# A change to a kernel

A Trainium2 kernel in raw Bass. Each change is traced through the code before it is run; then its result is given, and at the end why.

## The inputs

From the reference program:

~~~python
D_MODEL = 1024
BATCH = 1
SEQ = 1024
DEPTH = 2
CHUNK = 64
Q_BLOCK = 128
RMS_EPS = 1e-6
N_BUCKETS = 32
MAX_DISTANCE = 128
A_HEADS = 4
A_HEAD_DIM = 64
A_V_DIM = 2 * A_HEAD_DIM
A_WIDTH = A_HEADS * A_V_DIM
B_HEADS = 8
B_HEAD_DIM = 64
B_WIDTH = B_HEADS * B_HEAD_DIM
IDX_HEADS = 8
IDX_DIM = 64
TOPK_MAX = 256
BIAS_HEADS = A_HEADS + B_HEADS
L0_WIDTH = A_WIDTH + B_WIDTH
L0_SIZES = (A_HEADS * 2 * A_HEAD_DIM, A_HEADS * 2 * A_HEAD_DIM, A_WIDTH,
            B_WIDTH, B_HEAD_DIM, B_HEAD_DIM,
            IDX_HEADS * IDX_DIM, IDX_DIM, IDX_HEADS,
            L0_WIDTH)
L0_COLS = sum(L0_SIZES)
C_HEADS = 16
C_NOPE = 64
C_ROPE = 32
C_V = 64
Q_LORA = 384
KV_LORA = 256
C_WIDTH = C_HEADS * C_V
ROPE_THETA = 10000.0
L1_SIZES = (Q_LORA, KV_LORA, C_ROPE, C_WIDTH)
L1_COLS = sum(L1_SIZES)
N_EVEN = (DEPTH + 1) // 2
N_ODD = DEPTH // 2
DEPTH_2 = 1
HEAD_DIM = 64
MIX_WIDTH = D_MODEL
ATTN_WIDTH = MIX_WIDTH // 2
FOURIER_WIDTH = MIX_WIDTH - ATTN_WIDTH
Q_PER_KV = 4
def setup_inputs(seed=0):
    out = dict(first_inputs(seed))
    for name, value in second_inputs(seed + 1).items():
        if name != "x":
            out[name + "_2"] = value
    return out
def setup_inputs(seed=0):
    import zlib
    import numpy as np
    out = dict(_drawn_inputs(seed))
    spreads = {}
    factors = {'e_norm': 3.543,
     'e_lam_k1': 5.14,
     'e_lam_q2': 5.408,
     'e_subln': 7.591,
     'o_norm': 8.0,
     'o_q_norm': 8.0,
     'o_kv_norm': 8.0,
     'final_norm': 2.769,
     'rel_bias_2': 4.604,
     'b_ada_2': 3.554,
     'norm_mix_g_2': 8.0,
     'norm_ffn_g_2': 8.0,
     'b_fourier_2': 8.0,
     'q_norm_g_2': 8.0,
     'k_norm_g_2': 8.0,
     'sink_2': 8.0}
    for name, (base, spread) in spreads.items():
        noise = np.random.default_rng([zlib.crc32(name.encode()), seed]).standard_normal(out[name].shape)
        drawn = base * np.exp(spread * noise) if base else spread * noise
        out[name] = __import__('jax').numpy.asarray(drawn.astype(out[name].dtype))
    for name, factor in factors.items():
        out[name] = (out[name] * factor).astype(out[name].dtype)
    return out
~~~

## The kernel

This version passes the check below. Parts that the changes do not touch are left out, as marked.

~~~python
import math
from contextlib import ExitStack
import numpy as np
import concourse.bass as bass
from concourse import mybir
F32 = mybir.dt.float32
F32R = mybir.dt.float32r
I32 = mybir.dt.int32
U32 = mybir.dt.uint32
BF16 = mybir.dt.bfloat16
ALU = mybir.AluOpType
ACT = mybir.ActivationFunctionType
AX = mybir.AxisListType
P = 128
SEQ = 1024
D = 1024
NB = SEQ // P
# ... lines 18 to 29 left out
W_HEADS, W_KV, W_DIM = 8, 2, 64
EXPERTS, CAP, FF = 16, 128, 1024
REL_LEN, REL_ZERO = 512, 255
class Core:
    def __init__(self, nc, ctx):
        self.nc, self.ctx = nc, ctx
        self.scope = ctx
        self.taken = []
    def sb(self, name, shape, dtype=F32):
        return self.scope.enter_context(self.nc.sbuf_tensor(name, shape, dtype))
    def sem(self, name):
        self.taken.append(self.nc.alloc_semaphore(name=name))
        return self.taken[-1]
# ... lines 43 to 52 left out
class Chain:
    def __init__(self, core, name):
        self.sem, self.n, self.eng = core.sem(name), 0, None
    def note(self, ins):
        self.n += 1
        ins.then_inc(self.sem, 1)
    def wait(self):
        self.eng.wait_ge(self.sem, self.n)
    def __call__(self, ins):
        self.note(ins)
# ... lines 63 to 68 stand in the diff
        self.tab1 = k.sb("tab1", [32, 12])
        self.tab2 = k.sb("tab2", [32, 8])
        self.far = k.sb("tab_far", [12, 1])
        self.lamd = k.sb("lamd", [P, 4])
# ... lines 73 to 75 left out
    def load(self, e):
        a, in_ = self.a, self.in_
        e.dma_start(self.t.ident[:], a["c_ident"]).then_inc(in_, 16)
# ... lines 79 to 86 left out
        nc, ps = self.nc, self.t.ps
# ... lines 88 to 90 left out
    def dve_rows(self, e):
        nc, link, ps, rows_ = self.nc, self.link, self.t.ps, self.t.bias_rows
        link.eng = e
        e.wait_ge(self.pe_, 2)
        link(nc.vector.tensor_copy(self.far[:], ps[0:12, 4, 0:1]))
        nc.vector.tensor_scalar(rows_[0:12, :], ps[0:12, 4, :], self.far[:], 8.0, ALU.subtract, ALU.mult).then_inc(self.ready, 1)
# ... lines 97 to 115 left out
    def __init__(self, k, tag, t, src, gain, hT, ndim=D, keep=None, banks=range(4), xbuf=None, junk=None):
        self.nc, self.t, self.src, self.gain, self.hT, self.ndim = k.nc, t, src, gain, hT, ndim
        self.keep, self.banks = keep, banks
        self.kc = ndim // P
        per = min(4, self.kc)
# ... lines 121 to 159 left out
        for _ in self.dve_steps(e):
# ... lines 161 to 191 left out
class SummedNorm:
    BANKS, NG = 4, 2
    def __init__(self, k, tag, t, src, gain, split, whole, xbuf, last, early, mod=None, twice=False, gain_ahead=None):
        self.early, self.ahead = early, gain_ahead
        self.nc, self.t, self.src, self.gain, self.split, self.whole = k.nc, t, src, gain, split, whole
# ... lines 197 to 202 left out
        self.g_in, self.eps_set, self.sums = k.sem(f"{tag}_gin"), k.sem(f"{tag}_eps"), k.sem(f"{tag}_sums")
# ... lines 204 to 219 left out
    def act_roots(self, e):
        e.wait_ge(self.eps_set, 1)
        self.nc.scalar.activation(self.warm[:], self.eps[:], ACT.Sqrt)
        for i in range(2 if self.twice else 1):
            e.wait_ge(self.sums, i + 1)
            self.nc.scalar.activation(self.stat[:, 0, :], self.stat[:, 2, :] if i else self.t.sums[:, 0, 0:NB], ACT.Sqrt,
                                      bias=self.eps[:], scale=1.0 / D).then_inc(self.root, 1)
    def dve_roots(self, e):
# ... lines 228 to 234 left out
        V.tensor_tensor(part(0, self.last), part(0, self.last), part(0, NB), ALU.add).then_inc(self.sums, 1)
# ... lines 236 to 238 left out
        else:
            link(V.reciprocal(first, stat[:, 0, :]))
            link(V.tensor_tensor(stat[:, 2, :], first, first, ALU.mult))
            V.tensor_tensor(stat[:, 2, :], stat[:, 2, :], second, ALU.mult).then_inc(self.sums, 1)
# ... lines 243 to 266 left out
    def dve_move(self, e, b):
        V, t, dst = self.nc.vector, self.t, self.whole[b % 2]
        for i in range(self.NG):
            g, c = b * self.NG + i, 4 * i
            bank = g % self.BANKS
# ... lines 272 to 280 left out
    def act_high(self, e, b):
        e.wait_ge(self.moved, (b + 1) * self.NG)
        self.nc.scalar.activation(self.split[0][:, :, b * P:(b + 1) * P], self.whole[b % 2], ACT.Copy).then_inc(self.highs, 1)
# ... lines 284 to 287 left out
class RowSums:
    def __init__(self, k, tag, t, junk, x=None, gain=None, gain_in=None):
        self.nc, self.t, self.junk, self.x, self.gain, self.gain_in = k.nc, t, junk, x, gain, gain_in
        self.squared, self.weighted = k.sem(f"{tag}_rows_squared"), k.sem(f"{tag}_rows_weighted")
    def square(self, out, rows, i, col):
        return self.nc.scalar.activation(out, rows, ACT.Square, accum_out=self.t.sums[:, i, col:col + 1])
    def act(self, e, at, m, i):
        y, col = at.y[m % 2][:], at.order[m]
        if self.gain is None:
            e.wait_ge(at.y_done, m + 1)
            self.square(self.junk[0], y, 0, col).then_inc(self.squared, 1)
        elif i == 0:
            e.wait_ge(self.weighted, m + 1)
            self.square(y, y, 0, col).then_inc(self.squared, 1)
        else:
            e.wait_ge(self.squared, 2 * m + 1)
            self.square(y, self.x(m), 1, col).then_inc(self.squared, 1)
    def act_half(self, e, at, i):
        m, c = NB - 1, slice(512 * i, 512 * i + 512)
        col = NB if i else at.order[m]
        if self.gain is None:
            e.wait_ge(self.squared, m)
        e.wait_ge(*at.ended(i))
        self.square(self.junk[0][:, c], at.y[m % 2][:, c], 0, col)
        if self.gain is not None:
            e.wait_ge(self.weighted, m + i + 1)
            self.square(self.junk[1][:, c], self.x(m)[:, c], 1, col)
    def dve(self, e, at, m):
        if self.gain is not None:
            e.wait_ge(self.gain_in, 16)
            e.wait_ge(at.y_done, m + 1)
            self.nc.vector.tensor_tensor(self.x(m), at.y[m % 2][:], self.gain, ALU.mult).then_inc(self.weighted, 1)
    def dve_half(self, e, at, i):
        m, c = NB - 1, slice(512 * i, 512 * i + 512)
        if self.gain is not None:
            e.wait_ge(*at.ended(i))
            self.nc.vector.tensor_tensor(self.x(m)[:, c], at.y[m % 2][:, c], self.gain[:, c], ALU.mult).then_inc(self.weighted, 1)
# ... lines 325 to 333 left out
class Projection:
# ... lines 335 to 350 left out
    def load(self, e, i):
# ... lines 352 to 354 left out
        for c, ap in self.strips[i].loads:
            e.dma_start(self.w[slot][:, :, c:c + ap.shape[1]], rows(ap)).then_inc(self.w_in[slot], 16)
    def sp(self, e, after=(), before=None):
# ... lines 358 to 385 left out
    def pe_group(self, e, i, j):
        nc, hT = self.k.nc, self.hT
        s, w, g = self.strips[i], self.w[self.slot[i]], self.turn[i, j]
        bank = self.banks[g % len(self.banks)]
# ... lines 390 to 427 left out
class FirstWeights:
    def __init__(self, k, tag, w, rooms, gain):
        self.w, self.rooms, self.came = w, rooms, k.lasting_sems(f"{tag}_first_in", 2)
        self.gain, self.gain_in = gain, k.lasting_sems(f"{tag}_gain_in", 1)[0]
    def load_gain(self, e, of):
        e.dma_start(self.gain[:], of).then_inc(self.gain_in, 16)
    def load(self, e, half):
        e.dma_start(self.rooms[half], rows(self.w)[:, half * KD // 2:(half + 1) * KD // 2, :]).then_inc(self.came[half], 16)
class SplitProjection(Projection):
# ... lines 437 to 446 left out
    def load_half(self, e, i, half):
        n, (_, ap) = self.strips[i].n, self.strips[i].loads[0]
        if i > (self.first is not None):
            e.wait_ge(self.lows, 2 * i - 1 + half)
        e.dma_start(self.raw[half][:, :, 0:n], rows(ap)[:, half * KD // 2:(half + 1) * KD // 2, :]).then_inc(self.raw_in[half], 16)
# ... lines 452 to 528 left out
    def pe_group(self, e, i, j):
        s, g, slot = self.strips[i], self.turn[i, j], self.slot[i]
        bank = self.banks[g % len(self.banks)]
# ... lines 532 to 534 left out
        for c in range(KD):
            if c % (KD // 2) == 0:
                e.wait_ge(self.lows, 2 * i + c // (KD // 2) + 1)
            if s.kind == "T":
                half, col = s.at(j)
                out, wide, tokens = self.t.ps[:, bank, :], slice(col * P, col * P + P), slice(half * 512, (half + 1) * 512)
            else:
                out, wide, tokens = self.t.ps[:, bank, 0:s.n], slice(0, s.n), slice(j * P, (j + 1) * P)
            wh, wl = self.w[slot][:, c, wide], self.low[slot][:, c, wide]
            xh, xl = (x[:, c, tokens] for x in self.norm.split)
# ... lines 545 to 568 left out
class GateTurnedSpill:
# ... lines 570 to 575 left out
    def put(self, strip):
        def put(e, at, ps):
# ... lines 578 to 582 left out
            return self.nc.scalar.nop()
# ... lines 584 to 597 left out
    def __init__(self, block, maps, values, chunk=None, joined=False, out=None, after=None):
        self.block, self.maps, self.values, self.chunk, self.joined = block, maps, values, chunk, joined
        self.out, self.after = out, after
        self.width = maps[0].width
        self.nk = self.width // P
        self.groups = [(c, min(4, self.nk - c)) for c in range(0, self.nk, 4)]
        self.sides = (0,) if joined else (0, 1)
class Turn:
    def __init__(self, n, engine, moved, slot, used):
# ... lines 607 to 617 stand in the diff
        width = max(u.width for u in pairs)
        self.p = tiles.get("p") or [sb(f"{tag}_p{i}", [P, width]) for i in range(4)]
        self.pT = [sb(f"{tag}_pT{i}", [P, 4 * P]) for i in range(4)]
        self.mixT = tiles.get("mixT") or [sb(f"{tag}_mixT{i}", [P, self.per, P]) for i in range(2)]
        self.stat = sb(f"{tag}_stat", [P, 6, 8])
        self.y = tiles.get("y") or [sb(f"{tag}_y{i}", [P, D]) for i in range(2)]
# ... lines 624 to 626 left out
        self.over = tiles.get("over") or [sb(f"{tag}_over{i}", [P, P]) for i in range(2)]
# ... lines 628 to 634 left out
        if heads:
            self.normed = sem(f"{tag}_normed")
            self.mix = [sb(f"{tag}_mix{i}", [P, heads * P]) for i in range(2)]
# ... lines 638 to 641 left out
        for u, pair in enumerate(pairs):
# ... lines 643 to 649 left out
            if heads and u % self.per == heads + 2:
# ... lines 651 to 654 left out
            if rows and u >= 2 * self.per and u % self.per == rows.TURN:
# ... lines 656 to 660 left out
            elif rows and u >= 2 * self.per and u % self.per == rows.TURN + 1:
# ... lines 662 to 672 left out
    def S(self, u, side):
        if self.pairs[u].width > 512:
            return self.t.ps[:, 2 * side:2 * side + 2, :].rearrange("p b n -> p (b n)")
        return self.t.ps[:, 2 * side + u % 2, :]
    def steps(self):
        U = len(self.pairs)
# ... lines 679 to 687 left out
    def pe_scores(self, e, *heads):
        nc = self.k.nc
        todo = []
        for u, side in heads:
# ... lines 692 to 698 left out
        for c, side, u in sorted(todo):
            pair = self.pairs[u]
# ... lines 701 to 704 left out
    def pe_turn(self, e, u, g):
        nc, pair = self.k.nc, self.pairs[u]
        c, n = pair.groups[g]
        for side in pair.sides:
# ... lines 709 to 714 left out
            for j in range(n):
                last = nc.tensor.transpose(self.t.ps[:, x.bank, j * P:(j + 1) * P],
                                           self.p[2 * (u % 2) + side][:, (c + j) * P:(c + j + 1) * P], self.t.ident[:])
            last.then_inc(self.turned, 1)
    def pe_sum(self, e, u):
        nc, pair = self.k.nc, self.pairs[u]
        if u:
            e.wait_ge(self.mixed, u)
        if self.aside:
            self.aside(e, u)
        if not pair.joined:
            e.wait_ge(self.inverse, self.inverse_by[u])
            nc.tensor.transpose(self.t.ps[:, 6, P:2 * P], self.over[u % 2][:], self.t.ident[:])
# ... lines 728 to 741 left out
    def chunk_ready(self, e, n, c):
        if c < self.heads:
            e.wait_ge(self.moved["dve"], self.turns[self.per * n + self.heads + 2, "mix"].moved)
        else:
            e.wait_ge(self.mixed, self.per * n + max(0, c - (KD - self.per)) + 1)
    def pe_pieces(self, e, pieces):
        nc, t = self.k.nc, self.t
        for n, h, c in pieces:
# ... lines 750 to 756 left out
            if self.split:
                last = self.split.pe(e, n, h, c)
# ... lines 759 to 765 left out
    def pe(self, e):
        for far, nxt, cur in self.steps():
            groups = len(self.pairs[cur].groups) if cur is not None else 0
            first = [(far, 0)] if far is not None else []
            second = [(nxt, 1)] if nxt is not None else []
            if self.tiled and far in (0, 1):
# ... lines 772 to 777 stand in the diff
                self.pe_scores(e, *(second + first if self.tiled else second))
            if groups > 1:
                self.pe_turn(e, cur, 1)
            if cur is not None:
                self.pe_turn_mix(e, cur)
                if self.rows:
                    self.rows.pe(e, self, cur)
# ... lines 785 to 790 stand in the diff
            self.rows.pe_end(e, self)
        else:
            self.pe_pieces(e, self.last_pieces())
    def pe_turn_mix(self, e, u):
        if (u, "mix") not in self.turns:
# ... lines 796 to 800 left out
        for c in range(self.heads):
            last = self.k.nc.tensor.transpose(self.t.ps[:, x.bank, c * P:(c + 1) * P], self.mix[n % 2][:, c * P:(c + 1) * P],
                                              self.t.ident[:])
        last.then_inc(self.turned, 1)
    def dve_move_mix(self, e, u):
# ... lines 806 to 809 left out
        if n == 0:
            e.wait_ge(self.gained, 1)
        e.wait_ge(self.turned, x.n + 1)
        flat = lambda ap: ap[:, 0:self.heads, :].rearrange("p c n -> p (c n)")
        self.k.nc.vector.scalar_tensor_tensor(flat(self.mixT[n % 2]), self.t.ps[:, x.bank, 0:self.heads * P], self.gain[:],
                                              flat(self.gate), ALU.mult, ALU.mult).then_inc(self.moved["dve"], 1)
    def move(self, e, engine, u, g):
        pair = self.pairs[u]
        n = pair.groups[g][1] * P
        for side in pair.sides:
# ... lines 820 to 825 left out
            dst, src = self.pT[x.slot][:, 0:n], self.t.ps[:, x.bank, 0:n]
# ... lines 827 to 830 left out
    def act_exp(self, e, u, side):
        nc, pair, v = self.k.nc, self.pairs[u], 2 * u + side
# ... lines 833 to 850 left out
    def act(self, e):
        self.k.nc.scalar.activation(self.warm[:], self.t.ident[:, 0:1], ACT.Exp)
        for _, nxt, cur in self.steps():
# ... lines 854 to 857 left out
            if cur is not None:
                for g in range(len(self.pairs[cur].groups)):
                    self.move(e, "act", cur, g)
                if self.rows:
                    self.rows.act(e, self, cur)
                if self.split:
                    self.split.act(e, self, cur)
# ... lines 865 to 880 left out
    def dve_top(self, e, u, side):
# ... lines 882 to 885 left out
        S, top, far = self.S(u, side), st[:, 0, s], None
# ... lines 887 to 899 left out
        else:
            if m.adds[0][0] and m.sink is None:
                far = st[:, 4, s]
                link.note(nc.vector.reduce_max(far, S[:, 0:m.adds[0][0]], AX.X))
            link(add_max(*m.adds[0]))
        if far is not None:
            nc.vector.tensor_scalar(st[:, 1, s], top, far, -self.scale, ALU.max, ALU.mult).then_inc(self.topped, 1)
# ... lines 907 to 934 left out
    def dve_out(self, e, u):
# ... lines 936 to 939 left out
        if u % self.per == 0:
            if n >= 2:
                e.wait_ge(self.made, 2 * (n - 1))
                if self.heads:
                    e.wait_ge(self.turned, self.turns[u - 2 * self.per + self.heads + 2, "mix"].n + 1)
# ... lines 945 to 960 left out
        for far, nxt, cur in self.steps():
# ... lines 962 to 982 left out
    def load_gate(self, e, n, half, gateT_d):
        if n:
            if half == 0 and self.heads:
                e.wait_ge(self.moved["dve"], self.turns[self.per * (n - 1) + self.heads + 2, "mix"].moved)
# ... lines 987 to 989 left out
        e.dma_start(self.gate[:, c, :], gateT_d[self.order[n], :, c, :]).then_inc(self.gate_in[half], 16)
# ... lines 991 to 1013 left out
class OutSplit:
# ... lines 1015 to 1019 left out
        scope = k.scope
# ... lines 1021 to 1024 left out
        k.scope = scope
# ... lines 1026 to 1030 left out
    def load(self, e, w):
        for i in range(2):
            e.dma_start(self.raw[:, 2 * i:2 * i + 2, :], rows(w)[:, self.FIRST + 2 * i:self.FIRST + 2 * i + 2, :]).then_inc(self.raw_in[i], 16)
# ... lines 1034 to 1077 left out
class RowLogits:
    TURN, COL, CONST = 2, 384, 256
    def __init__(self, k, a, t, gain, y):
        self.nc, self.t, self.a, self.gain, self.y = k.nc, t, a, gain, y
# ... lines 1082 to 1084 left out
        scope = k.scope
# ... lines 1086 to 1088 left out
        k.scope = scope
# ... lines 1090 to 1098 left out
    def load(self, e):
        e.dma_start(self.wr[:], rows(self.a["w_router_2"][0])).then_inc(self.g_in, 16)
# ... lines 1101 to 1128 left out
    def pe(self, e, at, u):
        b = u // at.per - 2
        if b >= 0 and u % at.per == self.TURN:
            e.wait_ge(at.y_done, b + 1)
            for i in range(2):
# ... lines 1134 to 1136 left out
                self.turn(x.bank, self.y[b], i).then_inc(at.turned, 1)
# ... lines 1138 to 1156 left out
    def pe_end(self, e, at):
        last = at.last_pieces()
        at.pe_pieces(e, last[:KD])
        e.wait_ge(at.exped, 2 * len(at.pairs))
# ... lines 1161 to 1167 left out
        e.wait_ge(at.mixed, len(at.pairs))
# ... lines 1169 to 1182 left out
    def act(self, e, at, u):
        b = u // at.per - 2
        if b >= 0 and u % at.per == self.TURN:
            if b >= 2:
                e.wait_ge(at.turned, at.turns[u - 2 * at.per + 1, "part"].n + 1)
            for i in range(2):
                x = at.turns[u, "row", i]
                e.wait_ge(at.turned, x.n + 1)
                self.nc.scalar.activation(*self.moved(b, x.bank, i), ACT.Copy).then_inc(at.moved["act"], 1)
            self.square(e, b).then_inc(self.squared, 1)
        elif b >= 0 and u % at.per == self.TURN + 1:
# ... lines 1194 to 1197 left out
            self.nc.scalar.activation(self.parts[b % 2][:], self.t.ps[:, x.bank, 0:P], ACT.Copy).then_inc(at.moved["act"], 1)
    def act_end(self, e, at):
        e.wait_ge(at.turned, at.turns[len(at.pairs) - 1, "part"].n + 1)
# ... lines 1201 to 1226 left out
def layer0(k, a, t):
    with ExitStack() as persist:
        k.scope = persist
# ... lines 1230 to 1233 left out
        k.scope = persist
# ... lines 1235 to 1242 left out
        with ExitStack() as proj:
            k.scope = proj
            gate = layer0_project(k, a, t, early, qaT, kaT, va, qbT, kb, vw, sel, bias)
# ... lines 1246 to 1298 left out
        self.nc, self.t, self.src, self.gain, self.x = k.nc, t, src, gain, room.x
        self.gains, self.junk = room.relu[0][:], room.turned[:]
        self.split = [k.sb(f"l0_hT{part}", [P, KD, SEQ], F32R) for part in "hl"]
# ... lines 1302 to 1359 left out
class SplitStrips:
    BANKS = range(4, 8)
# ... lines 1362 to 1373 left out
    def load_own(self, e, i):
        e.dma_start(self.own[i], rows(self.strips[i].loads[0][1])).then_inc(self.own_in, 16)
# ... lines 1376 to 1402 left out
    def pe_group(self, e, i, j):
        nc, s, g = self.k.nc, self.strips[i], self.turn[i, j]
        bank = self.BANKS[g % 4]
# ... lines 1406 to 1459 left out
def layer0_project(k, a, t, early, qaT, kaT, va, qbT, kb, vw, sel, bias):
# ... lines 1461 to 1469 left out
    gate = GateStrips(k, [t.bias_rows[:], k.sb("l0_gate", [P, 512])[:]], t.gateT_d)
# ... lines 1471 to 1555 left out
        block = s.enter_context(nc.Block())
# ... lines 1557 to 1698 left out
    return gate
def layer0_attend(k, a, t, qaT, kaT, va, qbT, kb, vw, sel, bias, gate):
    nc = k.nc
    with ExitStack() as scope:
        k.scope = scope
# ... lines 1704 to 1712 left out
        squared, done, gained, ops = k.sem("l0_squared"), k.sem("l0_pool_done"), k.sem("l0_gained"), 0
# ... lines 1714 to 1745 left out
        pairs = []
        for n, b in enumerate(order):
# ... lines 1748 to 1750 left out
            for h in range(A_HEADS):
                maps = [Map(qaT[r, h, q], kaT[r, h, 0:w], w, [near(h, b)]) for r in halves]
                pairs.append(Pair(b, maps, lambda c, _, h=h: va[:, c, h * A_V:(h + 1) * A_V], joined=True,
                                  out=(n % 2, slice(h * A_V, (h + 1) * A_V)), after=lambda e, n=n, h=h: squares(e, n, h)))
            for c in range(B_HEADS // 2):
# ... lines 1756 to 1760 left out
                    maps.append(Map(qbT[r, c, q], kb[r, 0, 0:w], w, adds))
                pairs.append(Pair(b, maps, lambda j, _: vw[:, j, 0:B_DIM], A_HEADS + c))
        def add_end(e, n, y):
            e.wait_ge(x_in[n % 2], 16 * (n // 2 + 1))
# ... lines 1765 to 1771 stand in the diff
        first = FirstWeights(k, "l1", a["o_w_in"][0][:, 0:n], first_rooms, t.next_gain)
        early_rows = k.sb("l0_early_rows", [P, D])[:]
        block = scope.enter_context(nc.Block())
        @block.sync
        def _(e):
            e.dma_start(subln[:], a["e_subln"][0].unsqueeze(1), allow_slow_non_contiguous=True).then_inc(gain_in, 16)
            gate.wait_stored(e)
            for half in range(2):
                at.load_gate(e, 0, half, t.gateT_d)
            e.dma_start(wo[:], rows(a["e_w_o"][0])).then_inc(w_in, 16)
# ... lines 1782 to 1794 left out
            e.wait_ge(at.exped, 2 * len(pairs))
# ... lines 1796 to 1809 left out
        def _(e):
            e.wait_ge(gain_in, 16)
            nc.gpsimd.tensor_scalar(subln[:], subln[:], 1.0 - LAM_INIT, None, ALU.mult).then_inc(gained, 1)
# ... lines 1813 to 1818 left out
def layer1(k, a, t, before):
    nc = k.nc
    KQ, KK = Q_LORA // P, KV_LORA // P
    with ExitStack() as persist:
        k.scope = persist
# ... lines 1824 to 1828 left out
        with ExitStack() as proj:
            k.scope = proj
            gate = layer1_project(k, a, t, proj, lat, qlT, klT, raw, early, before)
        k.scope = persist
        return layer1_attend(k, a, t, lat, qlT, klT, raw, gate, early)
# ... lines 1834 to 1858 left out
def layer1_project(k, a, t, scope, lat, qlT, klT, raw, early, before):
    nc = k.nc
    k.scope = scope
# ... lines 1862 to 1869 left out
    gate = GateTurnedSpill(k, "l1", t.gateT_d, [flat[0][:, 0:512], flat[0][:, 512:1024]])
# ... lines 1871 to 1881 left out
        block = s.enter_context(nc.Block())
# ... lines 1883 to 1936 left out
class Modulation:
# ... lines 1938 to 1952 left out
    def load(self, e, i):
        part, c = i // 4, i % 4 * 2
        e.dma_start(self.w[i % 2][:], rows(self.W[c * P:(c + 2) * P, part * self.n:(part + 1) * self.n])).then_inc(self.w_in[i % 2], 16)
# ... lines 1956 to 1962 left out
    def step(self, e, i):
# ... lines 1964 to 1980 left out
        if i % 4 == 3:
            pool.nop().then_inc(self.whole, 1)
# ... lines 1983 to 1995 left out
class HeadPairs:
    def __init__(self, k, a, t, lat, qlT, klT, raw, gate, early):
        self.k, self.nc, self.a, self.t, self.gate = k, k.nc, a, t, gate
        self.cos, self.sin, self.rope_in, self.wqr_in, self.wv_in = early.cos, early.sin, early.rope_in, early.wqr_in, early.wv_in
        sb, sem = k.sb, k.sem
# ... lines 2001 to 2013 left out
        self.gain = ql[:, 2 * SEQ:3 * SEQ]
# ... lines 2015 to 2082 left out
    def bank(self, u, side, part):
# ... lines 2084 to 2122 left out
    def sp(self, e):
# ... lines 2124 to 2126 left out
        self.gate.wait_stored(e)
# ... lines 2128 to 2295 left out
        for far, _, cur in self.steps():
# ... lines 2297 to 2331 left out
    def act_project(self, e, f, bank):
# ... lines 2333 to 2336 left out
        self.nc.scalar.activation(dst[:, half], self.t.ps[:, bank, :], ACT.Copy).then_inc(self.proj_high, 1)
# ... lines 2338 to 2372 left out
    def act(self, e, ada):
# ... lines 2374 to 2380 left out
        def split_rope():
            e.wait_ge(self.wqr_in, 48)
            for c in range(3):
                if c == 2:
                    self.gate.wait_stored(e)
# ... lines 2386 to 2425 left out
        for _, nxt, cur in self.steps():
# ... lines 2427 to 2481 left out
    def dve_project(self, e, f, bank):
# ... lines 2483 to 2488 left out
        self.nc.vector.tensor_tensor(low[:, half], self.t.ps[:, bank, :], high[:, half].bitcast(F32), ALU.subtract).then_inc(self.proj_low, 1)
# ... lines 2490 to 2590 left out
        for far, nxt, cur in self.steps():
# ... lines 2592 to 2643 left out
        k.scope = scope
        at = HeadPairs(k, a, t, lat, qlT, klT, raw, gate, early)
        ada = Modulation(k, a, t, early)
        block = scope.enter_context(k.nc.Block())
# ... lines 2648 to 2664 left out
class ModulationRows:
# ... lines 2666 to 2670 left out
    def pe(self):
        self.nc.tensor.transpose(self.t.ps[0:self.NM, 7, 0:P], self.t.mod[:], self.t.ident[:]).then_inc(self.turned, 1)
# ... lines 2673 to 2680 left out
def mixing(k, a, t, ufT, qtok, gain, before):
    with ExitStack() as persist:
        k.scope = persist
# ... lines 2684 to 2689 left out
        k.scope = persist
# ... lines 2691 to 2697 left out
        k.scope = persist
# ... lines 2699 to 2704 left out
        def load_window(e, wo):
            e.dma_start(bias[:, :, :], offset_bias(t.rel2_d, range(8), P, 3 * P)).then_inc(b_in, 16)
            e.dma_start(sink[:], a["sink_2"].broadcast_to([P, W_HEADS])).then_inc(b_in, 16)
            e.dma_start(wo[:], rows(a["w_out_2"][0])[:, 0:KD // 2, :]).then_inc(w_in, 16)
# ... lines 2709 to 2713 left out
def mixing_project(k, a, t, scope, before, ufT, qtok, v, qT, kk, raw, bd, small, bcol):
    nc, ps = k.nc, t.ps
# ... lines 2716 to 2739 left out
    sums = [k.sb(f"f_sum{i}", [P, SEQ // 4]) for i in range(2)]
# ... lines 2741 to 2746 left out
    block = scope.enter_context(nc.Block())
# ... lines 2748 to 2766 left out
    def _(e):
        def turn(b):
# ... lines 2769 to 2774 left out
            nc.tensor.transpose(ps[:, at + 1, 0:P], ktok[:, b, :], t.ident[:]).then_inc(turned, 1)
# ... lines 2776 to 2821 left out
    def _(e):
# ... lines 2823 to 2825 left out
        heads = ((qtok, W_HEADS, 0), (ktok, W_KV, W_HEADS))
# ... lines 2827 to 2858 left out
def fourier_stage(k, a, t, ufT, yfT, bd, bcol, load_next, next_out, router):
    nc, ps = k.nc, t.ps
    PAIRS, QUARTER = 4, SEQ // 4
    with ExitStack() as scope:
        k.scope = scope
# ... lines 2864 to 2871 left out
        block = scope.enter_context(nc.Block())
        @block.sync
        def _(e):
            for i, n in enumerate(("c_seq_cos", "c_seq_sin")):
                e.dma_start(seq[i][:].rearrange("p b r m -> p b (r m)"), rows(a[n])).then_inc(seq_in[i], 16)
# ... lines 2877 to 2941 left out
def window_attend(k, a, t, yfT, qT, kk, v, keep, bias, first, g1, sink, w_in, b_in, router):
    nc = k.nc
    with ExitStack() as scope:
        k.scope = scope
# ... lines 2946 to 2948 left out
        pairs = []
# ... lines 2950 to 2961 left out
        def add_end(e, b, y):
# ... lines 2963 to 2965 left out
            nc.gpsimd.tensor_tensor(xb[b % 2][:], xb[b % 2][:], t.sums[:, 0, b:b + 1].broadcast_to([P, D]), ALU.mult).then_inc(normed, 1)
            e.wait_ge(normed, b + 1)
            return nc.gpsimd.tensor_tensor(y[:], y[:], xb[b % 2][:], ALU.add)
        split = OutSplit(k, t, first, lambda b: yfT[:, :, b * P:(b + 1) * P], router.under_shift)
        at = PairAttention(k, "a2", t, pairs, W_DIM ** -0.5, True,
                           None, None,
                           (w_in, 32), None, add_end, mover=lambda side: "dve" if side else "act", tiles={"y": keep}, rows=router, split=split,
                           aside=lambda e, u: router.pe_beside(e, at, u))
        added = k.sem("w_added")
        at.end = added, 0
        block = scope.enter_context(nc.Block())
# ... lines 2977 to 2995 left out
        def _(e):
# ... lines 2997 to 2999 left out
            def add(y, c, b, sem):
                nc.vector.scalar_tensor_tensor(y[:, c], xb[b % 2][:, c], t.sums[:, 0, b:b + 1], y[:, c], ALU.mult, ALU.add).then_inc(sem, 1)
# ... lines 3002 to 3022 left out
        k.scope = persist
        weights = ExpertWeights(k, a)
# ... lines 3025 to 3033 left out
class ExpertWeights:
    SLOTS, RAWS = 3, 4
    HK = KD // 2
    GATE, UP, DOWN = range(3)
    def __init__(self, k, a):
# ... lines 3039 to 3041 left out
        self.raw = [k.sb(f"x_raw{i}", [P, self.HK, FF])[:] for i in range(self.SLOTS)]
        self.k = k
        self.w = [[k.sb(f"x_w{i}{part}", [P, self.HK, FF], F32R) for part in "hl"] for i in range(self.SLOTS)]
        self.w_in = k.sems("x_w_in", self.RAWS)
        self.high_made = k.sem("x_w_high")
        self.split = k.sem("x_w_split")
# ... lines 3048 to 3054 left out
    def load(self, e, n, m, x):
        half = slice((n % 2) * self.HK * P, (n % 2 + 1) * self.HK * P)
        src = self.mats[m][x, half, :] if isinstance(x, int) else self.mats[m][bass.ds(x, 1), half, :].rearrange("a b c -> (a b) c")
        e.dma_start(self.raw[n % self.RAWS], rows(src)).then_inc(self.w_in[n % self.RAWS], 16)
# ... lines 3059 to 3063 left out
    def high(self, e, n):
        if n < self.N:
            i = n % self.SLOTS
            e.wait_ge(self.w_in[n % self.RAWS], 16 * (n // self.RAWS + 1))
            if n >= self.SLOTS:
                e.wait_ge(self.used, n - self.SLOTS + 1)
            self.nc.scalar.activation(self.w[i][0][:].rearrange("p k n -> p (k n)"),
                                      self.raw[n % self.RAWS].rearrange("p k n -> p (k n)"), ACT.Copy).then_inc(self.high_made, 1)
    def low(self, e, n, engine=None):
        if n < self.N:
            i = n % self.SLOTS
            e.wait_ge(self.high_made, n + 1)
            high, rest = (x[:].rearrange("p k n -> p (k n)") for x in self.w[i])
            (engine or self.nc.vector).tensor_tensor(rest, self.raw[n % self.RAWS].rearrange("p k n -> p (k n)"), high.bitcast(F32),
                                                     ALU.subtract).then_inc(self.split, 1)
def router_stage(k, a, t, keep, at, gate_w, token, weights, gather):
    nc, ps = k.nc, t.ps
    E, HALF = EXPERTS, NB // 2
    with ExitStack() as scope:
        k.scope = scope
# ... lines 3084 to 3089 left out
        val = k.sb("r_val", [48, CAP])
        idx = k.sb("r_idx", [48, CAP], U32)
        flip = k.sb("r_flip", [48, 2, CAP])
        other = k.sb("r_other", [P, 2 * E])
        later = k.sb("r_later", [P, 2, E])
# ... lines 3095 to 3101 stand in the diff
        const = ps[:, 6, RowLogits.CONST:RowLogits.CONST + E].unsqueeze(1).broadcast_to([P, NB, E])
        @block.sync
        def _(e):
            for n in range(weights.SLOTS):
                weights.load_at(e, n)
            at.stored(e)
        @block.gpsimd
        def _(e):
            for b in range(NB):
                e.wait_ge(scaled, b + 1)
                e.dma_start(t.xn_d[b * P:(b + 1) * P, :], keep[b]).then_inc(x_out, 16)
            for n in range(weights.SLOTS):
                weights.low(e, n, nc.gpsimd)
            e.wait_ge(x_out, 16 * NB)
            e.wait_ge(told, 1)
            gather(0)
        @block.tensor
        def _(e):
            e.wait_ge(soft, 1)
# ... lines 3121 to 3132 stand in the diff
            nc.scalar.activation(stat[:, 0, :], t.sums[:, 1, 0:NB], ACT.Sqrt, bias=eps[:], scale=1.0 / D).then_inc(root, 1)
            nc.scalar.activation(warm[:], eps[:], ACT.Exp)
            e.wait_ge(sub, 1)
            nc.scalar.activation(a_, a_, ACT.Exp).then_inc(ex, 1)
            at.stored(e)
# ... lines 3138 to 3140 left out
            for n in range(weights.SLOTS):
                weights.high(e, n)
        @block.vector
        def _(e):
# ... lines 3145 to 3147 left out
            nc.vector.tensor_tensor(t.sums[:, 1, last:last + 1], t.sums[:, 1, last:last + 1], t.sums[:, 1, NB:NB + 1], ALU.add).then_inc(summed, 1)
# ... lines 3149 to 3159 left out
            e.wait_ge(turned, 1)
            link(nc.vector.tensor_copy(affT[:], ps[0:48, 0, :]))
            for i in range(CAP // 8):
                c = slice(8 * i, 8 * i + 8)
# ... lines 3164 to 3169 stand in the diff
            e.wait_ge(listed, 1)
            first, first_at = (ps[:, 3, i * E:(i + 1) * E] for i in range(2))
            second, second_at = (other[:, i * E:(i + 1) * E] for i in range(2))
            link(nc.vector.tensor_copy(other[:], ps[:, 1, 0:2 * E]))
# ... lines 3174 to 3178 left out
def expert_stage(k, a, t, gate_w, token, gain, weights, room, gather, gathered):
    nc, ps = k.nc, t.ps
    HK, SLOTS, RAWS, w = weights.HK, weights.SLOTS, weights.RAWS, weights.w
    GATE, UP, DOWN = weights.GATE, weights.UP, weights.DOWN
    w_used, w_split = weights.used, weights.split
    done = lambda x, m: weights.at(x, m) + 2
    LAST = EXPERTS - 1
    with ExitStack() as scope:
        k.scope = scope
# ... lines 3188 to 3200 left out
        block = scope.enter_context(nc.Block())
        flat = lambda ap: ap.rearrange("p k n -> p (k n)")
        @block.sync
        def _(e):
            e.dma_start(g2[:], t.mod_d[5 * D:6 * D].unsqueeze(0).broadcast_to([P, D])).then_inc(small, 16)
            for n in range(SLOTS, 12):
                if n == SLOTS:
# ... lines 3208 to 3239 left out
        def _(e):
            def turn_x(x):
                if x < EXPERTS:
# ... lines 3243 to 3248 left out
                    for c in range(KD):
                        last = nc.tensor.transpose(ps[:, 4 + c // 4, (c % 4) * P:(c % 4 + 1) * P], xg[:, c * P:(c + 1) * P], t.ident[:])
                        if c % 4 == 3:
                            last.then_inc(xturn, 1)
            def turn_h(x):
                e.wait_ge(hready, x + 1)
                for c in range(KD):
                    last = nc.tensor.transpose(ps[:, 2 + c // 4, (c % 4) * P:(c % 4 + 1) * P], h[:, c * P:(c + 1) * P], t.ident[:])
                    if c % 4 == 3:
                        last.then_inc(hturn, 1)
            def chunk(x, lhs, m, bank, i, c):
                n = weights.at(x, m) + i
                high, low = w[n % SLOTS]
                for j, (l, r) in enumerate(((lhs[0], high), (lhs[0], low), (lhs[1], high))):
                    for half in range(2):
                        last = nc.tensor.matmul(ps[:, bank + half, :], l[:, i * HK + c, :], r[:, c, half * 512:(half + 1) * 512],
# ... lines 3265 to 3267 left out
            def gate(x, between=None):
# ... lines 3269 to 3300 left out
            def last_down():
                n = weights.at(LAST, DOWN)
                e.wait_ge(silu, LAST + 1)
                for half in range(2):
                    cols = slice(half * 512, (half + 1) * 512)
                    for i in range(2):
                        e.wait_ge(w_split, n + i + 1)
                        e.wait_ge(hsplit, 2 * LAST + i + 1)
                        high, low = w[(n + i) % SLOTS]
                        for c in range(HK):
                            for j, (l, r) in enumerate(((last_hT[0], high), (last_hT[0], low), (last_hT[1], high))):
# ... lines 3312 to 3318 stand in the diff
                gate(x + 1, x)
                if x == LAST - 1:
                    up(LAST)
                down(x)
# ... lines 3323 to 3447 left out
    t.ps = k.ctx.enter_context(k.nc.psum_tensor("ps", [P, 8, 512], F32))
    t.ident = k.sb("ident", [P, P])
# ... lines 3450 to 3459 left out
    t.sums = k.sb("row_sums", [P, 2, NB + 1])
    return t
def constants():
# ... lines 3463 to 3465 left out
    far = 8 + (np.log(np.maximum(n, 1).astype(np.float32) / np.float32(8)) / np.float32(math.log(16))
# ... lines 3467 to 3492 left out
        k.scope = ctx
        ufT = k.sb("m_ufT", [P, 4, SEQ])
        qtok = k.sb("m_q", [P, NB, W_HEADS * W_DIM])
        gain = k.sb("e_gain", [P, KD])
# ... lines 3497 to 3518 left out
~~~

## The check

Each version is built for the chip and then run in the instruction-level simulator with its race detector on. The run must end, and the outputs must be finite and agree with the reference within bounds. A version can fail by a data race, a semaphore race, a deadlock, NaN or inf, wrong values, a read of memory that it has not written, or a refusal by the build. The simulator fills memory that was never written with NaN and refuses most reads of bytes that still belong to an earlier tile. The race detector takes semaphore waits and drains, with what follows from them, as order. Queue order serves between TensorE's matmuls and transposes, except in the row-tile case below; on another engine it does not order a compute instruction's write after an earlier compute instruction's read, whatever the distance. It also counts as data races, when nothing orders them, two engines on one PSUM bank and 32-partition quadrant, reads included; two matmuls from different row tiles of one tiling mode into one bank and quadrant; and two Pool instructions in which different Q7 cores both read or both write the same 16 partitions, the cores being counted from each operand's start partition. A wait on an engine's compute instruction covers its earlier compute instructions. Most reads of SBUF or PSUM bytes last written under another tensor's name are refused, padding included.

## Change 1, to the kernel above

~~~diff
--- before.py
+++ after.py
@@ -63,6 +63,9 @@
         self.wait()
 def rows(ap):
     return ap.rearrange("(k p) n -> p k n", p=P)
+def keep_busy(k, t, bank, n):
+    for _ in range(n):
+        k.nc.tensor.matmul(t.ps[:, bank, 0:P], t.ident[:], t.ident[:], start=True, stop=True)
 class Tables:
     def __init__(self, k, a, t, onehot, band, lamv, lamp):
         self.nc, self.a, self.t, self.onehot, self.band, self.lamv, self.lamp = k.nc, a, t, onehot, band, lamv, lamp
@@ -607,11 +610,11 @@
         self.n, self.bank, self.engine, self.moved, self.slot, self.used = n, 4 + n % 2, engine, moved, slot, used
 class PairAttention:
     def __init__(self, k, tag, t, pairs, scale, tiled, lhs_out, w_out, w_in, gate_in, add_end, q_ready=None, mover=None,
-                 gate=None, aside=None, heads=0, gain=None, gained=None, tiles={}, sums=None, rows=None, split=None):
+                 gate=None, aside=None, heads=0, gain=None, gained=None, tiles={}, sums=None, rows=None, split=None, busy=0):
         self.k, self.t, self.pairs, self.scale, self.tiled = k, t, pairs, scale, tiled
         self.lhs_out, self.w_out, self.w_in, self.gate_in, self.add_end = lhs_out, w_out, w_in, gate_in, add_end
         self.q_ready, self.gate, self.aside, self.heads, self.gain, self.gained = q_ready, gate, aside, heads, gain, gained
-        self.per, self.sums, self.rows, self.split = len(pairs) // NB, sums, rows, split
+        self.per, self.sums, self.rows, self.split, self.busy = len(pairs) // NB, sums, rows, split, busy
         self.order = [pairs[i * self.per].block for i in range(NB)]
         mover = mover or (lambda side: "act")
         sb, sem = k.sb, k.sem
@@ -772,6 +775,8 @@
                 first, second = ([(0, 0), (0, 1)], []) if far == 0 else ([(1, 0)], [])
             if self.heads:
                 self.pe_scores(e, *second, *first)
+            if far is not None and far < self.per:
+                keep_busy(self.k, self.t, 7, self.busy)
             if groups:
                 self.pe_turn(e, cur, 0)
             if not self.heads:
@@ -785,6 +790,8 @@
                 self.pe_pieces(e, self.pieces(cur))
             if not self.tiled:
                 self.pe_scores(e, *first)
+            if cur is not None and cur < self.per:
+                keep_busy(self.k, self.t, 7, self.busy)
             if cur is not None:
                 self.pe_sum(e, cur)
         if self.rows:
@@ -1765,7 +1772,7 @@
             return nc.gpsimd.tensor_tensor(y[:], y[:], xb[n % 2][:], ALU.add)
         at = PairAttention(k, "a0", t, pairs, A_DIM ** -0.5, True, lambda n, b, c: at.mixT[n % 2][:, c, :], wo,
                            (w_in, 16), g_in, add_end, gate=gT, heads=A_HEADS, gain=subln, gained=gained,
-                           sums=RowSums(k, "l0", t, [k.sb("l0_junk", [P, D])[:]]))
+                           sums=RowSums(k, "l0", t, [k.sb("l0_junk", [P, D])[:]]), busy=2)
         n = (Q_LORA + KV_LORA + C_ROPE) // 2
         first_rooms = [x[:, 0:KD // 2 * n].rearrange("p (k n) -> p k n", n=n)
                        for x in (k.sb("l0_room", [P, EARLY0])[:], kaT[:].rearrange("p h n -> p (h n)"))]
@@ -3095,7 +3102,8 @@
         x_out, summed, root, scaled = k.sem("r_x_out"), k.sem("r_summed"), k.sem("r_root"), k.sem("r_scaled")
         sub, ex, soft, turned, chosen, listed, told = (k.sem(f"c_{n}") for n in ("sub", "exp", "soft", "turned", "chosen", "listed", "told"))
         link = Chain(k, "r_chain")
-        block = scope.enter_context(nc.Block())
+        late = k.sem("c_late")
+        block = scope.enter_context(nc.Block(no_gpsimd_drain=True))
         a_ = aff[:].rearrange("p j (i n) -> p (j i) n", n=32)[:, :, 0:E]
         per = lambda ap: ap.unsqueeze(2).broadcast_to([P, NB, E])
         products = ps[:, 6, RowLogits.COL:RowLogits.COL + NB * E].rearrange("p (b n) -> p b n", n=E)
@@ -3121,12 +3129,15 @@
             for j in range(HALF):
                 last = nc.tensor.transpose(ps[0:64, 0, j * P:(j + 1) * P], aff[:, j, :], t.ident[:])
             last.then_inc(turned, 1)
+            e.wait_ge(late, 1)
+            keep_busy(k, t, 7, 28)
             e.wait_ge(chosen, 1)
             nc.tensor.transpose(ps[:, 3, 0:E], val[0:E, :], t.ident[0:E, 0:E])
             nc.tensor.transpose(ps[:, 3, E:2 * E], flip[0:E, 1, :], t.ident[0:E, 0:E])
             for i in range(2):
                 last = nc.tensor.transpose(ps[:, 1, i * E:(i + 1) * E], flip[32:32 + E, i, :], t.ident[32:32 + E, 32:32 + E])
             last.then_inc(listed, 1)
+            keep_busy(k, t, 7, 14)
         @block.scalar
         def _(e):
             e.wait_ge(summed, 1)
@@ -3164,6 +3175,8 @@
                 link(nc.vector.max(val[:, c], affT[:]))
                 link(nc.vector.max_index(idx[:, c], val[:, c], affT[:]))
                 link(nc.vector.match_replace(affT[:], val[:, c], affT[:], TAKEN))
+                if i == CAP // 8 - 5:
+                    nc.vector.nop().then_inc(late, 1)
             nc.vector.tensor_copy(flip[0:E, 1, :], idx[0:E, :])
             nc.vector.tensor_copy(flip[32:48, 0, :], val[32:48, ::-1])
             nc.vector.tensor_copy(flip[32:48, 1, :], idx[32:48, ::-1]).then_inc(chosen, 1)
@@ -3312,7 +3325,9 @@
                                 last = nc.tensor.matmul(ps[:, half, :], l[:, i * HK + c, :], r[:, c, cols],
                                                         start=i + c + j == 0, stop=i == 1 and c == HK - 1 and j == 2)
                     last.then_inc(last_made, 1)
+            keep_busy(k, t, 7, 10)
             turn_x(0)
+            keep_busy(k, t, 7, 6)
             gate(0)
             for x in range(LAST):
                 up(x)
~~~

### Trace

1. The hunks, in order.
 - `keep_busy`: n float32 matmuls, `t.ident` by `t.ident`, into `t.ps[:, bank, 0:P]`, each with `start=True, stop=True`.
 - `PairAttention`: new `busy=0`, stored as `self.busy`.
 - `pe`: fillers into bank 7 while `far < self.per`, and again while `cur < self.per`.
 - `layer0_attend`: `busy=2`.
 - `router_stage`: new semaphore `late`, and `Block(no_gpsimd_drain=True)`.
 - Router PE: a wait on `late`, then 28 fillers, and 14 more after `listed`.
 - Router DVE: a `nop` that increments `late` in the selection loop.
 - Expert PE: 10 fillers before `turn_x(0)`, 6 after it.

2. Operands of the filler. The stationary operand is [128,128] and the moving one [128,128] float32. The output is 128 fp32 columns, 512 bytes, within one 2 KiB bank. `t.ident` is allocated once as "ident" and is the identity operand of transposes in all three stages, so its bytes are written under its own name before these reads: layer 0 attention transposes with it, and so do the router (`aff[:, j, :], t.ident[:]`) and `turn_x`. In the attention the first filler may precede the first transpose, but `Tables.load` fills ident before the attention's block, and its first users are earlier. The operands are legal.

3. Attention bank map. `S` for width above 512 takes banks `2*side` and `2*side+1`, so scores lie in 0 to 3. `Turn` gives `4 + n % 2`, banks 4 and 5. `pe_sum` transposes `over` into `ps[:, 6, P:2*P]`. Bank 7 is what remains for the output pieces, whose lines are left out. Question: can a filler with `start=True` clear an open accumulation there? By the Trainium skill's PSUM page, a `first_mm` matmul clears the written bits of its whole bank over the quadrants written, so a filler amid an open group would spoil the sum silently.

4. Trips in `pe`. Four A pairs and four pairs from `range(B_HEADS // 2)` give 8 per block, so `per = 8` and U = 64. Fillers run for far = 0..7 and cur = 0..7; at far = 8 or cur = 8 none run. Block 0's pieces need `chunk_ready(e, 0, c)`. For c < 4 that is the mix turn at u = 6; for c = 4..7 it is `mixed >= c + 1` with `KD - per = 0`, so c = 7 needs mixed ≥ 8. `mixed` reaches 8 only after `pe_sum(7)`, which PE issues after `pe_pieces(self.pieces(7))` in the same trip. A whole group for block 0 therefore cannot finish by cur = 7.

5. Could a partial group open at cur = 7? `last_pieces()` is sliced as `last[:KD]` in `pe_end`, so the final block's list after the loop begins with a full first half. `dve_out` at the start of block n ≥ 2 waits `made >= 2*(n-1)`, meaning blocks 0..n-2 are made by then. Both fit a schedule in which block n-1's pieces run in block n. The body of `pieces` is left out; the printed lines give nothing for cur < 8. The last filler comes at cur = 7, before any group in bank 7 opens and before DVE or ACT has a result to read there. PE-to-PE order is kept by the queue, and all fillers use the full array, so no row tile differs.

6. Other `PairAttention` users. "a2" passes no `busy`, so `range(0)` emits nothing. `far` and `cur` are compared with `per` only after the None test. `HeadPairs` does not inherit the class.

7. Router semaphore `late`. `CAP // 8` is 16, so `i == 11` occurs once and the value becomes 1. PE waits for 1 after `turned`, on which DVE's selection depends; DVE needs nothing from PE between `turned` and `listed`. PE then issues 28 fillers and waits `chosen`, which DVE raises without PE. No cycle forms. The `nop` stands behind `link`'s wait on the preceding `match_replace`, so its increment fires after that has completed. The fillers read only `t.ident`, and the real readers of `val` and `flip` still wait `chosen`, so nothing depends on the moment it fires.

8. Router banks. Printed accesses use bank 0 (`affT` source), bank 1 (`other`), bank 3 (`first`) and bank 6 (`products`, `const`). Nothing printed reads bank 7. The 14 closing fillers follow the increment of `listed`, and DVE's reads of banks 1 and 3 do not meet bank 7.

9. `no_gpsimd_drain=True`. Question: what Pool work can outlive the block? Pool issues eight stores, three `weights.low`, waits `x_out >= 128` and `told >= 1`, then `gather(0)`. The reads of `keep` have ended before that wait passes. `low` touches only `x_raw` and `x_w`, which belong to `weights`, allocated outside the router scope, so reused router space is not touched by it. The lows announce themselves through `split`, which the expert PE waits on.

10. A subtler question is the mixed increments of `split`: Pool gives 0 to 2 and another engine the later ones. `low(3)` waits `high_made >= 4`, and `high(3)` waits `used >= 1`, so that chain alone proves only `low(0)`. PE, however, first runs `turn_x(0)` on the gathered `xg`, and `gather(0)` is issued on Pool after all three lows; a wait that follows Pool's gather covers Pool's earlier instructions. The wait itself is in lines left out, as is the block exit, so this closes by the check's rule and not by a printed wait. A reload of `x_raw0` at n = 4 rests on left-out waits too; the same loop must protect n ≥ 7, whose lows come after this block.

11. Expert fillers. Ten precede `turn_x(0)`, which writes banks 4 and 5; six precede `gate(0)`. Whatever bank `gate` uses, its chunks come later on PE, and no reader has a signal before them. `turn_h` uses 2 and 3, `last_down` 0 and 1. A filler cannot split a group here.

12. Weighing. The fillers leave bank 7 before any consumer or open group exists, and `late` is met exactly once. The riskiest change is the dropped Pool drain, closed by `x_out`, by `split`, and by the gather that follows the three lows on Pool. A semaphore race on `split` is the remaining possibility. The forecast is that the version passes.

Verdict before the run: it passes the check (chance of passing: 77 in 100).

### Result

The version failed with a semaphore race.

~~~text
SemaphoreRace: DVE (I-26184) increments semaphore 204:x_w_split from 3 to 4 and is not ordered after SP (I-22355)'s wait for it >= 2, which can be met by Pool (I-22106) (incremented it to 2) and also by this update: on hardware the wait may pass after either.
~~~

## Trying a fix

The message says DVE raises `x_w_split` from 3 to 4 without order after SP's wait for 2, met by Pool's update to 2. The 4 is `low(3)`. It waits `high_made >= 4`; `high(3)` waits `used >= 1`, which vouches only for `low(0)`. Step 10 saw this, then closed it through `gather(0)`: wrongly, since a DMA's completion tells that Pool issued it, not that Pool's earlier `tensor_tensor` instructions completed. Until the change, the block's Pool drain put `low(0)` to `low(2)` before every DVE low; `no_gpsimd_drain=True` removed that. A repair can order DVE's first increment after Pool's three. A wait for `SLOTS` in `low` at n = 3 does so for every waiter on `split`, SP and PE alike, and the block still skips the drain.

~~~diff
--- before.py
+++ after.py
@@ -3080,4 +3080,6 @@
         if n < self.N:
             i = n % self.SLOTS
+            if n == self.SLOTS:
+                e.wait_ge(self.split, self.SLOTS)
             e.wait_ge(self.high_made, n + 1)
             high, rest = (x[:].rearrange("p k n -> p (k n)") for x in self.w[i])
~~~

DVE's update to 4 now follows a wait for 3, which only Pool's three lows can meet, so it follows both increments that SP counted; later DVE updates follow in turn. Pool's lows need only `high(0)` to `high(2)`, issued in the router block, so no cycle forms. The remaining risk is a second hazard that the missing drain exposes in left-out lines, such as reused space or another semaphore. That risk looks small. Chance of passing: 86 in 100.

The patched version passed the check.

The run confirms that DVE's wait for Pool's three increments removes the reported race and that no other fault shows; the patched version was not run on a chip. The patch cures the fault by a real order and keeps the fillers and the skipped drain. It gives up the overlap of DVE's `low(3)` with unfinished Pool lows. That `gather(0)` completes as a DMA is a guess at left-out lines. A wait for `SLOTS` on Pool before `gather(0)` might serve as well, if PE's left-out wait before `turn_x(0)` follows the gather.

## Why change 1 failed

The rule that decides is that of a wait for at least a count: an increment it did not count is safe when ordered after the wait, or after the increments that the wait counted. DVE's was ordered after neither. The Pool drain at the end of the router's block protected these lines before the change. On a chip, an early pass could let a reload overwrite rows Pool still reads. Whether DVE could outrun Pool's second low there was not run and is unclear.

The trace in hindsight. Step 10 had the semaphore and the short chain in hand, then closed the question by letting the gather cover Pool's earlier instructions. That was assumed: the body of `gather` is left out, and it is likely a DMA. The Trainium skill's PSUM page, on engine and sequencer instructions, says the sequencer waits for earlier work to be dispatched, not completed.

Step 9 asked whether memory was reused and relied on the lows announcing themselves through `split`. It overlooked that the drain made all three counts final before the next block. In the printed code, `low` with `engine=None` gives increments of the same semaphore to `nc.vector`, and no printed Pool line waits for `split`. Those two facts called for an order of the later increments after the earlier ones, or after the waits that counted the earlier ones.

Step 10 also came to the reload waits, likely the kind the message names, and let them rest on the loop having to protect n ≥ 7. It compared DVE's increment with Pool's lows and never asked whether that increment was ordered after SP's wait. Step 12 called the dropped drain closed by `x_out`, `split` and the gather, which was false: none of them was shown to order DVE's increment after Pool's second. It named this race as the remaining possibility, yet ranked it below a pass. The patched version supplies the missing order on DVE.

To carry over. When a block's Pool drain is dropped, check each semaphore that Pool's last compute instructions increment: if another engine increments it later, look for what orders that increment after each wait for a smaller count, or after the increments which that wait counted. A wait on Pool's final count before it is one such order. A DMA queued behind the compute does not by itself show that the compute has completed.
